# A change to a kernel

A Trainium2 kernel in raw Bass. Each change is traced through the code before it is run; then its result is given, and at the end why.

## The inputs

From the reference program:

~~~python
D_MODEL = 1024
BATCH = 1
SEQ = 1024
DEPTH = 1
DEC_BATCH = 8
DEC_SEQ = 8
PAST_LEN = 2048
PAGE_SIZE = 128
N_HEADS = 8
NOPE_DIM = 64
ROPE_DIM = 32
V_HEAD = 64
Q_LORA = 384
KV_LORA = 256
ATTN_WIDTH = N_HEADS * V_HEAD
CONV_CH = 512
CONV_K = 31
IN_WIDTH = Q_LORA + KV_LORA + ROPE_DIM + 2 * CONV_CH
MIX_WIDTH = ATTN_WIDTH + CONV_CH
D_FF = ((8 * D_MODEL // 3 + 255) // 256) * 256
PLE_DIM = 256
ROPE_THETA = 10000.0
Q_BLOCK = 128
EPS = 1e-6
NEG_INF = -1e30
SCALE = 1.0 / math.sqrt(NOPE_DIM + ROPE_DIM)
kernel_name = "hymba_conformer_mla_decoder_step"
F32 = jnp.float32
_drawn_inputs = setup_inputs
def setup_inputs(seed: int = 0) -> dict:
    key = jax.random.key(seed)
    ks = iter(jax.random.split(key, 48))
    def nrm(shape, scale=1.0):
        return jax.random.normal(next(ks), shape, F32) * scale
    def gain(n):
        return 1.0 + nrm((DEPTH, n), 0.05)
    n_pages = PAST_LEN // PAGE_SIZE
    n_used = DEC_BATCH * n_pages
    n_pool = n_used + n_used // 4
    page_table = jax.random.permutation(next(ks), n_pool)[:n_used].reshape(DEC_BATCH, n_pages).astype(jnp.int32)
    return {
        "x_prompt": nrm((BATCH, SEQ, D_MODEL)),
        "x_sample": nrm((DEC_BATCH, DEC_SEQ, D_MODEL)),
        "cache_ckv": nrm((DEPTH, n_pool, PAGE_SIZE, KV_LORA)),
        "cache_kpe": nrm((DEPTH, n_pool, PAGE_SIZE, ROPE_DIM)),
        "state_conv": nrm((DEPTH, DEC_BATCH, CONV_K - 1, CONV_CH), 0.5),
        "page_table": page_table,
        "p_prompt": nrm((DEPTH, BATCH, SEQ, PLE_DIM)),
        "p_sample": nrm((DEPTH, DEC_BATCH, DEC_SEQ, PLE_DIM)),
        "norm_mix": gain(D_MODEL),
        "w_in": nrm((DEPTH, D_MODEL, IN_WIDTH), D_MODEL ** -0.5),
        "q_lora_norm": gain(Q_LORA),
        "w_uq": nrm((DEPTH, Q_LORA, N_HEADS * (NOPE_DIM + ROPE_DIM)), Q_LORA ** -0.5),
        "kv_norm": gain(KV_LORA),
        "w_uk": nrm((DEPTH, KV_LORA, N_HEADS * NOPE_DIM), KV_LORA ** -0.5),
        "w_uv": nrm((DEPTH, KV_LORA, N_HEADS * V_HEAD), KV_LORA ** -0.5),
        "q_nope_norm": gain(NOPE_DIM),
        "k_nope_norm": gain(NOPE_DIM),
        "q_pe_norm": gain(ROPE_DIM),
        "k_pe_norm": gain(ROPE_DIM),
        "conv_w": nrm((DEPTH, CONV_K, CONV_CH), CONV_K ** -0.5),
        "conv_b": nrm((DEPTH, CONV_CH), 0.02),
        "conv_ln_g": gain(CONV_CH),
        "conv_ln_b": nrm((DEPTH, CONV_CH), 0.02),
        "norm_out_attn": gain(ATTN_WIDTH),
        "norm_out_conv": gain(CONV_CH),
        "w_out": nrm((DEPTH, MIX_WIDTH, D_MODEL), MIX_WIDTH ** -0.5),
        "norm_ffn": gain(D_MODEL),
        "w_gate": nrm((DEPTH, D_MODEL, D_FF), D_MODEL ** -0.5),
        "w_up": nrm((DEPTH, D_MODEL, D_FF), D_MODEL ** -0.5),
        "w_down": nrm((DEPTH, D_FF, D_MODEL), D_FF ** -0.5),
        "norm_ple": gain(D_MODEL),
        "w_ple_gate": nrm((DEPTH, D_MODEL, D_MODEL), D_MODEL ** -0.5),
        "w_ple_proj": nrm((DEPTH, PLE_DIM, D_MODEL), PLE_DIM ** -0.5),
    }
def setup_inputs(seed=0):
    import zlib
    import numpy as np
    out = dict(_drawn_inputs(seed))
    spreads = {}
    factors = {'q_pe_norm': 6.385,
     'conv_ln_b': 5.203,
     'norm_ple': 8.0,
     'q_nope_norm': 4.556,
     'k_nope_norm': 3.422}
    for name, (base, spread) in spreads.items():
        noise = np.random.default_rng([zlib.crc32(name.encode()), seed]).standard_normal(out[name].shape)
        drawn = base * np.exp(spread * noise) if base else spread * noise
        out[name] = __import__('jax').numpy.asarray(drawn.astype(out[name].dtype))
    for name, factor in factors.items():
        out[name] = (out[name] * factor).astype(out[name].dtype)
    return out
~~~

## The kernel

This version passes the check below. Parts that the changes do not touch are left out, as marked.

~~~python
from contextlib import ExitStack, contextmanager
import numpy as np
import concourse.bass as bass
from concourse import mybir
P = 128
DM = 1024
SEQ = 1024
NSEQ, TQ = 8, 8
NS = NSEQ * TQ
PAST, PAGE = 2048, 128
NPAGE = PAST // PAGE
NH, DN, DR, DV = 8, 64, 32, 64
DQ = DN + DR
QL, KL = 384, 256
CC, CK = 512, 31
# ... lines 16 to 18 left out
PLE = 256
# ... lines 20 to 22 left out
TILES = SEQ // P
NT = TILES + 1
NTOK = SEQ + NS
KC = DM // P
LC = KL // P
CCH = CC // P
HALF = 512
# ... lines 30 to 32 left out
DN_SAMPLE = {"P1": 0, "P2": 0, "P3": 1}
# ... lines 34 to 81 left out
LATW = QL + KL + DR
LAT = QL // P + LC
ZCOLS = ((0, QL), (QL, KL + DR))
# ... lines 85 to 90 left out
CW = NH // 2 * DN + 2 * QC
# ... lines 92 to 104 left out
COLS = {}
# ... lines 106 to 112 left out
    def link(self, ins):
        self.n += 1
        ins.then_inc(self.sem, 1)
        self.eng.wait_ge(self.sem, self.base + self.n)
    @contextmanager
    def loop(self, count, per):
        before = self.n
# ... lines 120 to 124 left out
def build(nc, A, O):
    ctx = ExitStack()
    with ctx:
        ctx.enter_context(nc.allow_non_contiguous_dma("weights by slices, gains broadcast"))
        def sb(name, shape, dt=F32):
            return ctx.enter_context(nc.sbuf_tensor(name, shape, dt))
        def sem(name):
            return ctx.enter_context(nc.semaphore(name))
        ident = sb("ident", [P, P])
        mhalf = sb("mhalf", [P, 4 * NH])
        gcol = sb("gcol", [P, NCOL])
        unit_out = sb("unit_out", [1, 3])
        stats = sb("stats", [P, 184])
# ... lines 138 to 148 left out
        act1_late = late("act1_late", N2, NTOK, F32)
        v5_late = late("v5_late", N2 + NTOK, TH, F32)
        B22_late = late("B22_late", N2 + NTOK + TH + 25, N2, F32R)
        w_pp_late = late_pair("w_pp_late", N2 + NTOK + TH + 25, PLE // P * DM)
        xn4_late = late("xn4_late", N2, DM, F32)
        causal = sb("causal", [P, P])
        self_mask = sb("self_mask", [NS, NS])
        inv_n = sb("inv_n", [P, 3])
        eps_n = sb("eps_n", [P, 3 * NH])
        with nc.sbuf_tensor("prob_s", [P, 2, 512], F32) as prob_s:
            pass
        g_q = sb("g_q", [P, QL])
        g_kv = sb("g_kv", [P, KL])
        g_kpe = sb("g_kpe", [P, DR])
        gq_col = sb("gq_col", [P, 1])
        gk_col = sb("gk_col", [P, 1])
        g_qpe = sb("g_qpe", [P, DR])
        ckvn = sb("ckvn", [P, KL])
        rope = sb("rope", [P, NT, DR])
        tapw = sb("tapw", [P, CCH, CK])
        table = sb("table", [1, NSEQ * NPAGE], I32)
        w_uv = sb("w_uv", [P, LC, NH * DV])
        qT_s = sb("qT_s", [DQ, NH, NS])
        kT_s = sb("kT_s", [DQ, NH, NS])
        with nc.sbuf_tensor("wo_hi7", [P, DM], F32R) as wo_hi7:
            pass
        w_uk = sb("w_uk", [P, LC, NH * DN])
        with nc.sbuf_tensor("wo_hi6", [P, DM], F32R) as wo_hi6:
            pass
        glu_s = sb("glu_s", [P, CCH, NSEQ, HIST + TQ])
        arena_cols = 50560
        with nc.sbuf_tensor("arena", [P, arena_cols], F32) as arena:
            pass
        def window(name, at, shape, dt):
            n = int(np.prod(shape))
            with ExitStack() as places:
                if at:
                    places.enter_context(nc.sbuf_tensor(name + "_before", [P, at], F32))
                w = places.enter_context(nc.sbuf_tensor(name, [P, n], dt))
            v = w[:, :]
            if len(shape) == 2:
                v = v.rearrange("p (a b) -> p a b", b=shape[1])
            if len(shape) == 3:
                v = v.rearrange("p (a b c) -> p a b c", b=shape[1], c=shape[2])
            return v
        class Region:
            def __init__(self, start):
                self.at = start
            def take_window(self, name, *shape):
                at = self.at
                self.take(*shape)
                return window(name, at, shape, F32)
            def take_split(self, name, *shape):
                at = self.at
                self.take(*shape)
                part = window(name, at, shape, F32R)
                return part.bitcast(F32), part
            def take(self, *shape, rows=P):
                n = int(np.prod(shape))
                v = arena[0:rows, self.at:self.at + n]
                self.at += n
                assert self.at <= arena_cols, (self.at, arena_cols)
                if len(shape) == 2:
                    v = v.rearrange("p (a b) -> p a b", b=shape[1])
                if len(shape) == 3:
                    v = v.rearrange("p (a b c) -> p a b c", b=shape[1], c=shape[2])
                if len(shape) == 4:
                    v = v.rearrange("p (a b c d) -> p a b c d", b=shape[1], c=shape[2], d=shape[3])
                return v
        R = Region(0)
        hA_hi, hA_hi_r = R.take_split("hA_hi", KC, NTOK)
        lo_at = R.at
        _, hA_lo_r = R.take_split("hA_lo", KC, NTOK)
        scr_at = R.at
        R = Region(0)
        qT = R.take(NH, TILES, P, rows=DQ)
        rt = R.take(4, NH, DR // 2)
        assert R.at <= lo_at
        R = Region(lo_at)
        kT = R.take(NH, TILES, P, rows=DQ)
        kh = R.take(NH, DQ)
        assert R.at <= scr_at + QL
        R = Region(scr_at)
        cqn = R.take(QL)
        prod = R.take(YQ, TQ, CK)
        kr = R.take(NT, DR)
        kn = R.take(DR)
        rk = R.take(4, DR // 2)
        y0_at = scr_at + 1280
        assert R.at <= y0_at
        R = Region(scr_at)
        tap_rows = R.take(CC)[0:CK, :]
        gain_rows = R.take(P)[0:NCOL, :]
        R = Region(y0_at)
        y0 = R.take(SEQ)
        y_s = R.take(CCH, NSEQ, TQ)
        glu_start = R.at
        glu = R.take(CCH, HIST + SEQ)
        shared_end = R.at
        R = Region(shared_end)
        wl_hi, wl_hi_r = R.take_split("wl_hi", KC, LATW)
        at = R.at
        wl_raw = R.take_window("wl_raw", KC, LATW)
        _, wl_lo_r = Region(at).take_split("wl_lo", KC, LATW)
        ring_at = R.at
        gw_hi, gw_hi_r, gw_raw, gw_lo_r = [], [], [], []
        for i in range(2):
            hi, hi_r = R.take_split(f"gw_hi{i}", KC, 2, P)
            at = R.at
            gw_raw.append(R.take_window(f"gw_raw{i}", KC, 2, P))
            gw_lo_r.append(Region(at).take_split(f"gw_lo{i}", KC, 2, P)[1])
            gw_hi.append(hi)
            gw_hi_r.append(hi_r)
        x_in = [R.take(DM) for _ in range(4)]
        hist = [x_in[1][:, 0:CC], x_in[2][:, 0:CC]]
        g_mix = R.take(DM)
        sig = [R.take(448), R.take(448)]
        gout = R.take(2, CC)
        glu_new = R.take(CCH, NS)
        one_row, gain_row = sig[0][0:1, 0:P], gout[0:1, :, :].rearrange("p a n -> p (a n)")
        EPS_AT = 183
        R = Region(ring_at)
        cT_hi, cT_hi_r = R.take_split("cT_hi", LAT, NTOK)
        _, cT_lo_r = R.take_split("cT_lo", LAT, NTOK)
        wq_hi, wq_hi_r = R.take_split("wq_hi", QL // P, NH * DQ)
        at = R.at
        wq_raw = R.take_window("wq_raw", QL // P, NH * DQ)
        _, wq_lo_r = Region(at).take_split("wq_lo", QL // P, NH * DQ)
        R = Region(shared_end)
# ... lines 278 to 283 left out
        wk_lo_r = [r for _, r in kv_split[LC:2 * LC]]
        wv_hi, wv_hi_r = zip(*kv_split[2 * LC:3 * LC])
        wv_lo_r = [r for _, r in kv_split[3 * LC:4 * LC]]
        R = Region(b_keep_end - 2 * CC)
# ... lines 288 to 291 left out
        R = Region(b_keep_end)
# ... lines 293 to 296 left out
        R = Region(0)
        pages1, kpe1 = R.take(NPAGE + 1, KL + 1), R.take(NPAGE, DR)
        s_tok = [R.take(NPAGE + 1, NS), R.take(NPAGE + 1, NS)]
        q_bd = R.take(NSEQ, 4, NS)
# ... lines 301 to 303 left out
        R = Region(b_keep_end)
        p_tok = R.take(NPAGE + 1, NS)
        pT_hi, pT_hi_r = zip(*(R.take_split(f"pT_hi{i}", 2 * LC, P) for i in range(2)))
        _, pT_lo_r = zip(*(R.take_split(f"pT_lo{i}", 2 * LC, P) for i in range(2)))
        kpeT = R.take(P)
# ... lines 309 to 324 left out
        _, cw_lo_r = R.take_split("cw_lo", LC, 2, CW)
# ... lines 326 to 332 left out
        R = Region(lo_at + TILES * NH * P)
# ... lines 334 to 338 left out
        R = Region(s_self_end)
        k_hi = [[R.take_split(f"k_hi1{hp}", SEQ) for hp in range(2)]]
        q_hi = [[[Region(spare[2 * hp + a]).take_split(f"q_hi1{hp}{a}", 512) for a in range(2)] for hp in range(2)]]
        R = Region(cw_end)
# ... lines 343 to 346 left out
        R = Region(0)
        x2 = R.take(NT, DM)
        assert R.at <= s_low_end
        R = Region(NT * DM)
        _, wo_hi01 = R.take_split("wo_hi01", 2, DM)
        assert R.at == s_low_end
        w_out = R.take_window("w_out", KC, DM)
        _, wo_lo_r = Region(s_low_end).take_split("wo_lo", KC, DM)
        w_out_end = R.at
        R = Region(w_out_end)
        raw_at = R.at
        w_raw = [R.take_window("w_raw0", 2, KC, P), R.take_window("w_raw1", 2, KC, P)]
        _, wo_hi23 = Region(w_out_end + 2 * DM).take_split("wo_hi23", 2, DM)
# ... lines 360 to 372 left out
        R = Region(h_end)
        xn2 = R.take(DM)
        assert R.at >= s_self_end
        _, wo_hi5 = R.take_split("wo_hi5", DM)
        assert R.at <= cw_end
        R = Region(cw_end)
        mixn = R.take(DM)
        m_hi, m_hi_r = R.take_split("m_hi", KC, P)
        _, m_lo_r = R.take_split("m_lo", KC, P)
        _, wo_hi4 = R.take_split("wo_hi4", DM)
        assert R.at <= kpe_end - NPAGE * DR
        R = Region(kpe_end - NPAGE * DR)
        conv_n = R.take(CC)
        ln_b = R.take(CC)
        R = Region(cw_end - CC)
# ... lines 388 to 400 left out
        for name, at in (("S3", NT * DM), ("A22", NT * DM + DM), ("A11", s_low_end), ("A12", s_low_end + DM), ("S4", s_low_end + 2 * DM),
                         ("S2", s_low_end + 3 * DM), ("S1", s_low_end + 4 * DM)):
# ... lines 403 to 430 left out
        R = Region(s_low_end)
# ... lines 432 to 440 left out
        R = Region(b_keep_end + 3 * N2)
        sg = R.take(DM)
        R = Region(h_end)
        y_out = [R.take(DM), R.take(DM)]
        R = Region(act_at)
        p_in = [R.take(PLE), R.take(PLE)]
        p_hi, p_hi_r = R.take_split("p_hi", PLE // P, P)
        _, p_lo_r = R.take_split("p_lo", PLE // P, P)
        xn4 = xn4_late
        ps = ctx.enter_context(nc.psum_tensor("ps", [P, 8, 512], F32))
        S = {}
        def s_(name):
            if name not in S:
                S[name] = sem(name)
            return S[name]
# ... lines 456 to 477 left out
        def nmax_of(g, k):
            _, _, i, hp = unit_of(g, k)
# ... lines 480 to 501 left out
        def OUT_COLS(b):
            n, q = NH // 2 * DN, QC
            return (slice(0, n), slice(n, n + q)) if b % 2 == 0 else (slice(q, n + q), slice(0, q))
        K0, PT_BANK, PE_BANK, O_BANK = 0, 4, 6, 7
        KPE_AT = CW - QC
        def KPE_BANK(b, q):
            return K0 + 3 if 4 * b + q < 4 * NSEQ - 1 else K0 + 1
        def QKV(i, n):
            return n if i == 0 else 3 * i - 1 + n
        def rows_of(t):
            return P if t < TILES else NS
        def nt_act(act, stage, n, src, rows, col, scratch):
            nc.scalar.activation(scratch[0:rows, :], src, ACT.Square,
                                 accum_out=st(col)[0:rows]).then_inc(s_(stage + "_sumsq"), 1)
        def nt_dve_mean(dve, stage, n, rows, col):
            dve.wait_ge(s_(stage + "_sumsq"), n)
            nc.vector.tensor_scalar(st(col + 1)[0:rows], st(col)[0:rows], 1.0 / DM, EPS, ALU.mult,
                                    ALU.add).then_inc(s_(stage + "_ms"), 1)
        def nt_dve_scale(dve, stage, n, src, rows, col, out):
            dve.wait_ge(s_(stage + "_rstd"), n)
            nc.vector.tensor_scalar(out[0:rows, :], src, st(col + 2)[0:rows], None,
                                    ALU.mult).then_inc(s_(stage + "_xn"), 1)
        def nt_pool(pool, stage, n, rows, col):
            pool.wait_ge(s_(stage + "_ms"), n)
            nc.gpsimd.tensor_tensor(st(col + 2)[0:rows], st(col + 1)[0:rows], mhalf[0:rows, 0:1],
                                    ALU.pow).then_inc(s_(stage + "_rstd"), 1)
        def nt_pe(pe, stage, n, rows, src, bank):
            pe.wait_ge(s_(stage + "_xn"), n)
            for k in range(KC):
                last = nc.tensor.transpose(ps[:, bank + k // 4, (k % 4) * P:(k % 4) * P + rows],
                                           src[0:rows, k * P:(k + 1) * P], ident[0:rows, 0:rows])
            last.then_inc(s_(stage + "_xT"), 1)
        def nt_dve_gain(dve, stage, n, rows, bank, gain, out):
# ... lines 535 to 583 left out
        Z_BANK = [4 - 2 * (t % 2) for t in range(TILES)] + [0]
# ... lines 585 to 587 left out
        def _(sp):
# ... lines 589 to 591 left out
            def load_gw(c, s):
                for u in range(2):
                    c0 = LATW + u * CC + c * P
                    sp.dma_start(gw_raw[s][:, :, u, :], win_v[:, :, c0:c0 + P]).then_inc(s_(f"gate_loaded{s}"), 16)
            load_x(0)
            load_x(1)
            sp.dma_start(gw_raw[0][:, :, 1, :], win_v[:, :, LATW + CC:LATW + CC + P]).then_inc(s_("first_loaded"), 16)
            for k in (slice(0, KC // 2), slice(KC // 2, KC)):
                sp.dma_start(gw_raw[0][:, k, 0, :], win_v[:, k, LATW:LATW + P]).then_inc(s_("gate_loaded0"), 16)
            load_x(2)
            for name in COLS:
                c0, k = COLS[name]
                sp.dma_start(gain_rows[c0:c0 + k, :], A[name][0].rearrange("(k p) -> k p", p=P)).then_inc(s_("consts"), 16)
# ... lines 605 to 613 left out
            sp.dma_start(wl_raw, win_v[:, :, 0:LATW]).then_inc(s_("wl_loaded"), 16)
# ... lines 615 to 679 left out
            def store_act(g, s):
# ... lines 681 to 683 left out
                else:
                    sp.dma_start(act_mid[bass.ds(g, 1), 1:3].rearrange("a b p n -> p (a b) n"),
                                 act_v[1][:, 0:SEQ].rearrange("p (b n) -> p b n", n=HALF)).then_inc(s_("act_stored1"), 16)
                sp.dma_start(act_s_mid[bass.ds(g, 1), s].rearrange("a p n -> (a p) n"), act_v[s][:, SEQ:NTOK]).then_inc(s_(f"act_stored{s}"), 16)
# ... lines 688 to 711 left out
            sp.wait_ge(s_("sc_done"), 4 * NSEQ)
# ... lines 713 to 811 left out
        def _(pool):
# ... lines 813 to 850 left out
            def stat_qk(i):
                r = rows_of(SEQ_TILES[i])
                pool.wait_ge(s_("qk_sums"), 2 * i + 1)
                ch.link(nc.gpsimd.tensor_tensor(st(132, 16)[0:r], st(108, 16)[0:r], eps_n[0:r, 0:16], ALU.add))
                power(st(156, 16)[0:r], st(132, 16)[0:r], 16).then_inc(s_("rstd_qk"), 1)
                pool.wait_ge(s_("qk_sums"), 2 * i + 2)
                ch.link(nc.gpsimd.tensor_tensor(st(148, 8)[0:r], st(124, 8)[0:r], eps_n[0:r, 16:24], ALU.add))
                power(st(172, 8)[0:r], st(148, 8)[0:r], 8).then_inc(s_("rstd_qk"), 1)
            def k_rope(i):
# ... lines 860 to 864 left out
                nc.gpsimd.tensor_copy(kh[0:r, :, DN:DQ], kr[0:r, t, :].unsqueeze(1).to_broadcast([r, NH, DR])).then_inc(s_("khr_ready"), 1)
            def taps_sample(i):
# ... lines 867 to 869 left out
                g = glu_s[:, c, b0:b0 + YQ, 0:TQ]
                rows = bass.AP(tensor=g.tensor, offset=g.offset, ap=[list(d) for d in g.ap] + [[1, CK]])
                w = tapw[:, c, :].unsqueeze(1).unsqueeze(1).to_broadcast([P, YQ, TQ, CK])
                nc.gpsimd.tensor_tensor(prod, rows, w, ALU.mult).then_inc(s_("ys_prod"), 1)
            for t in range(2, NT):
                stat_x(t)
            for i in range(4):
                pool.wait_ge(s_("w_high"), W_HIGH(f"wl{i}"))
                k = slice(2 * i, 2 * i + 2)
                nc.gpsimd.tensor_tensor(wl_lo_r[:, k, :], wl_raw[:, k, :], wl_hi[:, k, :], ALU.subtract).then_inc(s_("w_low_pool"), 1)
            stat_z(0)
            pool.wait_ge(s_("hist_ready"), 2)
            for i in range(1, NT):
                stat_z(i)
                if 4 <= i <= 6:
# ... lines 885 to 887 left out
                    if i == 6:
                        low.then_inc(s_("w_low_pool"), 1)
# ... lines 890 to 932 left out
            def low_q(b):
                pool.wait_ge(s_("w_high"), W_HIGH(f"cq{b}"))
                nc.gpsimd.tensor_tensor(cq(cw_lo_r, b), q_of(b), cq(cw_hi, b), ALU.subtract).then_inc(s_("w_low_pool"), 1)
# ... lines 936 to 941 left out
            nc.gpsimd.memset(q_bd, 0.0).then_inc(s_("self_place"), 1)
            nc.gpsimd.tensor_tensor(ident2, ident[:, 0:NS], ident[:, NS:2 * NS], ALU.add).then_inc(s_("self_place"), 1)
            def ln_pool(n, rows):
                pool.wait_ge(s_("var_ready"), n)
                nc.gpsimd.tensor_tensor(st(6)[0:rows], st(7)[0:rows], mhalf[0:rows, 0:1], ALU.pow).then_inc(s_("rstd_ln"), 1)
            def mix_pool(n, rows):
                pool.wait_ge(s_("msm_ready"), n)
                nc.gpsimd.tensor_tensor(st(22, 2)[0:rows], st(20, 2)[0:rows], mhalf[0:rows, 0:2], ALU.pow).then_inc(s_("rstd_m"), 1)
# ... lines 950 to 997 left out
            def low_pg(i, k):
                nc.gpsimd.tensor_tensor(w_pg_lo_r[i][:, k, :], w_pg[i][:, k, :], w_pg_hi[i][:, k, :], ALU.subtract).then_inc(s_("w_low_pool"), 1)
            def low_pp(k):
                nc.gpsimd.tensor_tensor(w_pp_lo_r[:, k, :], w_pp[:, k, :], w_pp_hi[:, k, :], ALU.subtract).then_inc(s_("w_low_pool"), 1)
# ... lines 1002 to 1012 left out
        def _(act):
            ch = Chain(act, s_("act_own"))
            act.dma_start(gain_row, A["norm_mix"][0].unsqueeze(0)).then_inc(s_("g_mix_loaded"), 16)
            def square_x(t):
# ... lines 1017 to 1020 left out
                nc.scalar.activation(y0[0:r, :], x_in[t % 4][0:r, :], ACT.Square, accum_out=st(t)[0:r]).then_inc(s_("row_sumsq"), 1)
# ... lines 1022 to 1040 left out
            def high_wl(i):
                act.wait_ge(s_("wl_loaded"), 16)
                k = slice(2 * i, 2 * i + 2)
                nc.scalar.activation(wl_hi_r[:, k, :], wl_raw[:, k, :], ACT.Copy).then_inc(s_("w_high"), 1)
# ... lines 1045 to 1083 left out
            act.dma_start(rope[:, 0:TILES, :], A["rope"][0:SEQ, :].rearrange("(t p) n -> p t n", p=P)).then_inc(s_("gains"), 16)
            act.dma_start(rope[0:NS, TILES, :], A["rope"][SEQ:NTOK, :]).then_inc(s_("gains"), 16)
# ... lines 1086 to 1096 left out
            sigmoid(6)
            high_gw(3)
            for j in range(7, NU):
                sigmoid(j)
            def square_z(i):
                r, b, z = rows_of(SEQ_TILES[i]), Z_BANK[i], 27 + 3 * i
                act.wait_ge(s_("z_done"), i + 1)
                if i >= 1:
                    act.wait_ge(s_("row_sumsq"), NT + i)
                else:
                    act.wait_ge(s_("hist_ready"), 1)
                if i == NT - 2:
# ... lines 1109 to 1112 left out
                nc.scalar.activation(ps[0:r, d + 1, KL:KL + DR], ps[0:r, b + 1, KL:KL + DR], ACT.Square,
# ... lines 1114 to 1201 left out
            def expo(g, k):
                c, _, i, hp = unit_of(g, k)
# ... lines 1204 to 1212 left out
            def long_copy(k):
                _, _, i, hp = unit_of(1, k)
                act.wait_ge(s_("pt_done"), turned(1, k))
                nc.scalar.activation(pT_long(hp, i), ps[:, 6, 0:(i - 3) * P].rearrange("p (j c) -> p j c", c=P), ACT.Copy).then_inc(s_("ptB_ready"), 1)
            def short_act(k):
                c, _, i, hp = unit_of(0, k)
# ... lines 1219 to 1260 left out
            def page_square(b, g):
# ... lines 1262 to 1266 left out
                if b >= 1:
                    act.wait_ge(s_("sc_used"), 4 * (b - 1) + g // 4 + 1)
                nc.scalar.activation(ksq[n % 2].rearrange("p (a n) -> p a n", a=2), ps[:, bank:bank + 2, kc], ACT.Square)
                nc.scalar.activation(s_raw[:, g, :].rearrange("p (a n) -> p a n", a=2), ps[:, bank:bank + 2, qc], ACT.Copy).then_inc(s_("ksq_ready"), 1)
            def kpe_copy(b, q):
                act.wait_ge(s_("kpT_done"), 4 * b + q + 1)
                nc.scalar.activation(kpeT, ps[:, KPE_BANK(b, q), KPE_AT:KPE_AT + P], ACT.Copy).then_inc(s_("kpT_ready"), 1)
# ... lines 1274 to 1545 left out
        def _(dve):
# ... lines 1547 to 1551 left out
            def low_x(t):
# ... lines 1553 to 1556 left out
                nc.vector.tensor_tensor(hA_lo_r[:, :, c], src, hA_hi[:, :, c], ALU.subtract).then_inc(s_("token_split"), 1)
# ... lines 1558 to 1572 left out
            def taps(count):
                for _ in range(count):
                    c, k = next(tap_list, (None, None))
                    if c is None:
                        return
                    if k == 0:
                        if c >= 1:
                            dve.wait_ge(s_("y_ready_c"), c)
                        dve.wait_ge(s_("glu_ready"), 1 + max(j for j, (cc, _) in enumerate(UNITS) if cc <= c))
                        ins = nc.vector.tensor_scalar(y_of(c), glu[:, c, 0:SEQ], tapw[:, c, 0:1], gcol[:, c + COLS["conv_b"][0]:c + COLS["conv_b"][0] + 1],
                                                      ALU.mult, ALU.add)
                    else:
                        ins = nc.vector.scalar_tensor_tensor(y_of(c), glu[:, c, k:k + SEQ], tapw[:, c, k:k + 1], y_of(c), ALU.mult, ALU.add)
                    if k == CK - 1:
                        ins.then_inc(s_("y_ready_c"), 1)
                    else:
                        ch.link(ins)
            def sum_sample(i):
# ... lines 1591 to 1594 left out
                nc.vector.tensor_scalar(out, out, gcol[:, c + COLS["conv_b"][0]:c + COLS["conv_b"][0] + 1], None, ALU.add).then_inc(s_("ys_summed"), 1)
# ... lines 1596 to 1606 left out
            nc.vector.tensor_copy(tapw[:, :, :], ps[:, CONST_BANK, 32:32 + CCH * CK].rearrange("p (c k) -> p c k", k=CK)).then_inc(s_("consts_ready"), 1)
# ... lines 1608 to 1650 left out
            def latents(i):
# ... lines 1652 to 1657 left out
                b, z = Z_BANK[i], 81 + 3 * i
                nc.vector.scalar_tensor_tensor(cqn[r, :], ps[r, b, 0:QL], st(z)[r], g_q[r, :], ALU.mult, ALU.mult)
                ch.link(nc.vector.scalar_tensor_tensor(kn[r, :], ps[r, b + 1, KL:KL + DR], st(z + 2)[r], g_kpe[r, :], ALU.mult, ALU.mult))
                nc.vector.scalar_tensor_tensor(ckvn[r, :], ps[r, b + 1, 0:KL], st(z + 1)[r], g_kv[r, :], ALU.mult, ALU.mult).then_inc(s_("lat_ready"), 1)
                rotate(kr[r, t, 0:HD2], kr[r, t, HD2:DR], kn[r, 0:HD2], kn[r, HD2:DR], rope[r, t, 0:HD2], rope[r, t, HD2:DR],
                       *(rk[r, j, :] for j in range(4))).then_inc(s_("kpe_ready"), 1)
            def low_c(i):
# ... lines 1665 to 1670 left out
                last.then_inc(s_("token_split"), 1)
            dve.wait_ge(s_("gains"), 16 * 8)
            dve.wait_ge(s_("pool_consts"), 2)
            dve.wait_ge(s_("consts_ready"), 1)
            ch.link(nc.vector.tensor_tensor(gq_col[0:DN, :], gq_col[0:DN, :], gk_col[0:DN, :], ALU.mult))
            ch.link(nc.vector.tensor_scalar(gq_col[0:DN, :], gq_col[0:DN, :], SCALE * DN, None, ALU.mult))
            ch.link(nc.vector.tensor_scalar(g_qpe[:, :], g_qpe[:, :], SCALE * DR ** 0.5, None, ALU.mult))
            def low_kv(hi, lo, w, name):
                dve.wait_ge(s_("w_high"), W_HIGH(name))
                for k in range(LC):
                    last = nc.vector.tensor_tensor(lo[k], w[:, k, :], hi[k], ALU.subtract)
                last.then_inc(s_("w_low_dve"), 1)
            taps(2)
            latents(0)
            taps(2)
            for i in range(1, NT):
                if i == NT - 1:
                    low_kv(wk_hi, wk_lo_r, w_uk, "wk")
                    low_c(i - 1)
                    latents(i)
                    continue
# ... lines 1692 to 1695 left out
                if i < NT - 2:
                    taps(2)
# ... lines 1698 to 1707 left out
            def rope_q(i):
# ... lines 1709 to 1712 left out
                ch.link(nc.vector.tensor_tensor(part, part, g_qpe[r, :].unsqueeze(1).to_broadcast([n, NH, DR]), ALU.mult))
# ... lines 1714 to 1734 left out
            dve.wait_ge(s_("z_done"), NT)
# ... lines 1736 to 1756 left out
            nc.vector.tensor_tensor(s_self[0:NS, :, :, :].rearrange("p h b q -> p h (b q)"),
                                    ps[0:NS, 2, :].rearrange("p (h n) -> p h n", h=NH),
                                    self_mask[:, :].unsqueeze(1).to_broadcast([NS, NH, NS]), ALU.add).then_inc(s_("self_ready"), 1)
            dve.wait_ge(s_("self_ready"), 1)
            def row_max(g, k):
                dve.wait_ge(s_("scores_done"), seq_of(g, k) + 1)
                if g == 0:
# ... lines 1764 to 1767 left out
                    nc.vector.tensor_tensor_reduce(out=row, in0=row, in1=short_mask[:, 4 * P - cols:4 * P], scale=-1.0, scalar=3e38,
                                                   op0=ALU.add, op1=ALU.min, accum_out=nmax_of(g, k)).then_inc(s_("nmax_ready"), 1)
# ... lines 1770 to 1781 left out
            def wide_copy(k):
                _, _, i, hp = unit_of(1, k)
                dve.wait_ge(s_("ptA_done"), k + 1)
                nc.vector.tensor_copy(pT_wide(hp, i), ps[:, 5, :].rearrange("p (j c) -> p j c", c=P)).then_inc(s_("ptA_ready"), 1)
            def short_dve(k):
                c, _, i, hp = unit_of(0, k)
# ... lines 1788 to 1815 left out
            def max_three(b, s):
                dve.wait_ge(s_("sc_used"), 4 * b + 3)
# ... lines 1818 to 1829 left out
            def out_lat(b, s):
# ... lines 1831 to 1834 left out
                ch.link(nc.vector.tensor_tensor(st(104), st(102), st(103), ALU.add))
# ... lines 1836 to 1843 left out
            def quad(b, s, q):
                dve.wait_ge(s_("rstdk_ready"), NSTAT * b + (q + 1 if q < 3 else NSTAT))
                dve.wait_ge(s_("sc_done"), 4 * b + q + 1)
                ch.link(nc.vector.tensor_tensor(s_part, s_raw[:, 4 * q:4 * q + 4, :].rearrange("p g (h q) -> p g h q", q=TQ),
                                                rstd_k[:, 4 * q:4 * q + 4, :].unsqueeze(3).to_broadcast([P, 4, NH, TQ]), ALU.mult))
                nc.vector.tensor_tensor(s_tok[s][:, 4 * q:4 * q + 4, :], s_part.rearrange("p g h q -> p g (h q)"),
                                        ps[:, PE_BANK, 0:4 * NS].rearrange("p (g n) -> p g n", n=NS), ALU.add).then_inc(s_("sc_used"), 1)
            def last_quad(b, s):
                quad(b, s, 3)
                ch.link(nc.vector.tensor_copy(s_tok[s][:, NPAGE, :].rearrange("p (h q) -> p h q", q=TQ),
                                              s_self[:, :, bass.ds(b, 1), :].rearrange("p h a q -> p (h a) q")))
                dve.wait_ge(s_("sc_used"), 4 * b + 4)
                col_max(b, s)
# ... lines 1857 to 1878 left out
            def variance(i):
                r = slice(0, rows_of(OUT_TILES[i]))
                dve.wait_ge(s_("var_sumsq"), i + 1)
                nc.vector.tensor_scalar(st(7)[r], st(24)[r], 1.0 / CC, EPS, ALU.mult, ALU.add).then_inc(s_("var_ready"), 1)
            def layer_norm(i):
# ... lines 1884 to 1888 left out
                nc.vector.tensor_tensor(conv_n[r, :], conv_n[r, :], ln_b[r, :], ALU.add).then_inc(s_("ln_ready"), 1)
            def mix_stat(i):
                r = slice(0, rows_of(OUT_TILES[i]))
                dve.wait_ge(s_("mix_sumsq"), i + 1)
                nc.vector.tensor_scalar(st(20, 2)[r], st(16, 2)[r], 1.0 / CC, EPS, ALU.mult, ALU.add).then_inc(s_("msm_ready"), 1)
# ... lines 1894 to 1917 left out
            def gain_h(i):
# ... lines 1919 to 1922 left out
                for b in range(2):
                    for th, at, r0, r1 in h_pieces(i):
                        rows = ps[:, 4 + b, :].rearrange("p (k c) -> p k c", c=P)[:, :, r0:r1]
# ... lines 1926 to 1940 left out
            def seq_dve(b, s, prev):
                for g in range(NPAGE):
# ... lines 1943 to 1953 left out
                    for g0, g1 in STAT_PAGES:
                        if g == g1 - 1:
                            dve.wait_ge(s_("ksum_done"), NPAGE * b + g + 1)
                            nc.vector.tensor_scalar(ms_k[:, g0:g1, :], ms_k[:, g0:g1, :], 1.0, DN * EPS,
                                                    ALU.mult, ALU.add).then_inc(s_("msk_ready"), 1)
# ... lines 1959 to 2074 left out
            def result(out, bank, add):
                nc.vector.tensor_tensor(two(out), bank_pair(bank), two(add), ALU.add).then_inc(s_("c_done"), 1)
# ... lines 2077 to 2149 left out
            def act_sums(g):
# ... lines 2151 to 2153 left out
                nc.vector.tensor_tensor(act_sum[:, 0, :], halves[0][:, 1, :], halves[1][:, 1, :], ALU.add).then_inc(s_("sum_ready"), 1)
# ... lines 2155 to 2232 left out
            def last_act_sums():
# ... lines 2234 to 2236 left out
                nc.vector.tensor_tensor(act_sum[:, 0, :], halves[0][:, 1, :], halves[1][:, 1, :], ALU.add).then_inc(s_("sum_ready"), 1)
# ... lines 2238 to 2243 left out
            def part_h4(j, b):
# ... lines 2245 to 2247 left out
                rows = ps[:, b, :].rearrange("p (k c) -> p k c", c=P)[:, :, 0:n]
# ... lines 2249 to 2258 left out
            def gated(j, h, count):
# ... lines 2260 to 2263 left out
                nc.vector.tensor_tensor(y_out[s][r, w], sg[r, w], x2[r, t, w], ALU.add).then_inc(s_("y_ready"), 1)
# ... lines 2265 to 2267 left out
            def add_sample(p):
                rows, w = slice(0, NS), slice(DN_SAMPLE[p] * HALF, (DN_SAMPLE[p] + 1) * HALF)
                dve.wait_ge(s_("dn_done"), DN_DONE[p, "s"])
                ch.link(nc.vector.tensor_tensor(x2[rows, TILES, w], x2[rows, TILES, w], ps[rows, DN_S_BANK[p], :], ALU.add))
                nc.vector.tensor_tensor(x2[rows, TILES, w], x2[rows, TILES, w], ps[NS:P, DN_S_BANK[p], :], ALU.add).then_inc(s_("dn_evac"), 1)
# ... lines 2273 to 2314 left out
            for j, t in enumerate(PLE_TILES):
# ... lines 2316 to 2320 left out
                if t == TILES:
# ... lines 2322 to 2324 left out
                    nc.vector.tensor_tensor(sg[0:NS, :], sg[0:NS, :], ps[0:NS, 3:5, :].rearrange("p a n -> p (a n)"), ALU.add).then_inc(s_("s_done"), 1)
# ... lines 2326 to 2338 left out
        def _(pe):
            ch = Chain(pe, None)
            mm, tr = nc.tensor.matmul, nc.tensor.transpose
# ... lines 2342 to 2346 left out
            def pair_mm(out, left, right, start, stop):
                mm(out, left, right[0], start=start, stop=False)
                return mm(out, left, right[1], start=False, stop=stop)
# ... lines 2350 to 2354 left out
            def turn_x(t):
                r = rows_of(t)
                pe.wait_ge(s_("a_xn"), t + 1)
                if t == 3:
                    pe.wait_ge(s_("consts_ready"), 1)
                elif t >= 2:
                    pe.wait_ge(s_("token_split"), {2: 1, 4: 3}.get(t, t))
# ... lines 2362 to 2370 left out
            def high_first(j, u, between=(), behind=(), side=False):
# ... lines 2372 to 2375 left out
                if X_BANK[3] in (GLU_BANK[j], GLU_BANK[j] + 1):
                    pe.wait_ge(s_("token_split"), 4)
# ... lines 2378 to 2390 left out
                pe.wait_ge(s_("token_split"), GTILES[b])
# ... lines 2392 to 2394 left out
            def unit(j, u):
                c, b = UNITS[j]
                at, n = GBLOCKS[b]
                if u == 1:
                    pe.wait_ge(s_("w_low_dve"), 1 if c == 0 else c + 2)
                    pe.wait_ge(s_("token_split"), GTILES[b])
# ... lines 2401 to 2434 left out
                unit(j, 1)
                unit(j, 0)
            def latent(i):
                t, r = SEQ_TILES[i], rows_of(SEQ_TILES[i])
                if i == 0:
                    pe.wait_ge(s_("w_low_pool"), 4)
                if i < 2:
                    pe.wait_ge(s_("glu_ready"), NU - 1)
                else:
                    pe.wait_ge(s_("lat_ready"), i - 1)
                c = slice(t * P, t * P + r)
                for b, (c0, n) in enumerate(ZCOLS):
                    for k in range(KC):
                        last = split_mm(ps[0:r, Z_BANK[i] + b, 0:n], (hA_hi_r[:, k, c], hA_lo_r[:, k, c]),
                                        (wl_hi_r[:, k, c0:c0 + n], wl_lo_r[:, k, c0:c0 + n]), start=(k == 0), stop=(k == KC - 1))
                last.then_inc(s_("z_done"), 1)
            def turn_c(i):
                r = rows_of(SEQ_TILES[i])
                pe.wait_ge(s_("lat_ready"), i + 1)
                if i >= 1:
                    pe.wait_ge(s_("token_split"), NT + i)
# ... lines 2456 to 2463 left out
            for c in range(CCH):
                tr(ps[0:HIST, GOUT_BANK, c * P:(c + 1) * P], glu[:, c, SEQ:SEQ + HIST], ident[:, :])
# ... lines 2466 to 2471 left out
            def expand_q(i):
                t, r = SEQ_TILES[i], rows_of(SEQ_TILES[i])
                c = slice(t * P, t * P + r)
                pe.wait_ge(s_("token_split"), NT + i + 1)
                if i == 0:
                    pe.wait_ge(s_("w_low_pool"), 5)
                    pe.wait_ge(s_("lat_ready"), NT - 1)
                else:
                    pe.wait_ge(s_("qk_copied"), 2 * i - 1)
                for a in range(2):
                    e = slice(a * QL, (a + 1) * QL)
# ... lines 2483 to 2493 left out
            def turn_qk(i):
# ... lines 2495 to 2507 left out
                else:
                    pe.wait_ge(s_("token_split"), 2 * NT)
# ... lines 2510 to 2664 left out
            def kpe_T(b, q):
                out = ps[:, KPE_BANK(b, q), KPE_AT:KPE_AT + P]
                tr(out, kpe[b % 2][:, 4 * q:4 * q + 4, :].rearrange("p g r -> p (g r)"), ident[:, :]).then_inc(s_("kpT_done"), 1)
            def page_K(b, g):
                n = NPAGE * b + g
                if g == 0:
                    pe.wait_ge(s_("w_low_pool"), 5 + b + 1)
                if n == 0:
                    pe.wait_ge(s_("o_evac"), NH)
                if n == 1:
                    pe.wait_ge(s_("yT_ready"), 2)
                pe.wait_ge(s_("clo_ready"), n // 2 + 1)
                if n >= 2:
# ... lines 2678 to 2680 left out
                for a in range(2):
                    for k in range(LC):
                        c, w = n % 2 * LC + k, W_COLS(b)
                        last = split_mm(ps[:, K0 + 2 * (n % 2) + a, 0:CW - QC], (pT_hi_r[n // 2 % 2][:, c, :], pT_lo_r[n // 2 % 2][:, c, :]),
                                        (cw_hi_r[:, k, a, w], cw_lo_r[:, k, a, w]), start=(k == 0), stop=(k == LC - 1))
                last.then_inc(s_("k_done"), 1)
            def kpe_scores(b, q):
                if 4 * b + q >= 1:
                    pe.wait_ge(s_("sc_used"), 4 * b + q)
                if b == 0 and q == 0:
                    pe.wait_ge(s_("abs_ready"), 4)
                pe.wait_ge(s_("kpT_ready"), 4 * b + q + 1)
                mm(ps[:, PE_BANK, 0:4 * NS], kpeT, q_bd[:, b, :, :].rearrange("p g n -> p (g n)"), start=True, stop=True).then_inc(s_("sc_done"), 1)
            def m_T(i):
                r = rows_of(OUT_TILES[i])
                if i >= 1:
                    pe.wait_ge(s_("m_hT"), 2 * i)
                else:
# ... lines 2699 to 2706 left out
            def wout(i, ks):
# ... lines 2708 to 2710 left out
                for k in ks:
# ... lines 2712 to 2715 left out
                    for h in range(2):
                        if r == NS:
                            last = pair_mm(ps[:, OUT[i % 2] + h, :], m_hi_r[:, k, :], (wo_hi_r[k][:, h * HALF:(h + 1) * HALF], wo_lo_r[:, k, h * HALF:(h + 1) * HALF]),
                                           start=(k == 0), stop=(k == KC - 1))
                            continue
# ... lines 2721 to 2753 left out
            def max_T(b):
                pe.wait_ge(s_("mpart_ready"), b + 1)
                mm(ps[0:NS, O_BANK, 0:P], m_part, ident[:, :], start=True, stop=True).then_inc(s_("max_done"), 1)
            def max_B(b):
                pe.wait_ge(s_("mrow_ready"), b + 1)
                mm(ps[:, O_BANK, P:P + NS], m_row[0:NS, :], ident[0:NS, 0:NS], start=True, stop=True).then_inc(s_("max_done"), 1)
# ... lines 2760 to 2899 left out
            for i, (p, k) in enumerate(DN_STEPS):
# ... lines 2901 to 2908 left out
                if p == "P2" and k == 0:
# ... lines 2910 to 2913 left out
                    continue
# ... lines 2915 to 2929 left out
            for j, t in enumerate(PLE_TILES):
# ... lines 2931 to 2938 left out
                for k in range(KC):
                    if k % 4 == 0:
                        pe.wait_ge(s_("h4_split"), 2 * j + k // 4 + 1)
                    if j == 0 and k % 2 == 0:
                        if k < KC // 2:
                            pe.wait_ge(s_("w_low_pool"), 5 + NSEQ + k + 2)
                        else:
                            pe.wait_ge(s_("w_low_pool"), 5 + NSEQ + PLE // P + k + 2)
                    left = (h4_hi_r[:, k, 0:r], h4_lo_r[:, k, 0:r])
                    right = (w_pg_hi_r[k // 4][:, k % 4, :], w_pg_lo_r[k // 4][:, k % 4, :])
                    for h in range(2):
                        w = slice(h * HALF, (h + 1) * HALF)
                        if t == TILES:
                            last = pair_mm(ps[:, 3 + h, :], h4_hi_r[:, k, :], (right[0][:, w], right[1][:, w]), start=(k == 0), stop=(k == KC - 1))
                        else:
                            last = split_mm(ps[0:r, 3 + h, :], left, (right[0][:, w], right[1][:, w]), start=(k == 0), stop=(k == KC - 1))
                last.then_inc(s_("pg_done"), 1)
                if j + 1 < NT:
                    nt_pe(pe, "c", NT + j + 2, rows_of(PLE_TILES[j + 1]), xn4, 0)
                pe.wait_ge(s_("ppT_ready"), j + 1)
                if j == 0:
                    pe.wait_ge(s_("w_low_pool"), 5 + NSEQ + KC // 2 + PLE // P)
                    pe.wait_ge(s_("dn_evac"), len(DN_TILES))
                else:
                    pe.wait_ge(s_("y_ready"), j)
                left = [(p_hi_r[:, k, 0:r], p_lo_r[:, k, 0:r]) for k in range(PLE // P)]
                for h in range(2):
                    w = slice(h * HALF, (h + 1) * HALF)
                    for k in range(PLE // P):
                        last = split_mm(ps[0:r, 5 + h, :], left[k], (w_pp_hi_r[:, k, w], w_pp_lo_r[:, k, w]), start=(k == 0), stop=(k == PLE // P - 1))
# ... lines 2969 to 2976 left out
_OUTS = [(1, SEQ, DM), (NSEQ, TQ, DM), (1, 1, SEQ, KL), (1, 1, SEQ, DR), (1, 1, HIST, CC),
         (1, NSEQ, TQ, KL), (1, NSEQ, TQ, DR), (1, NSEQ, HIST, CC)]
def rope_rows():
    pos = np.concatenate([np.arange(SEQ), np.tile(PAST + np.arange(TQ), NSEQ)]).astype(np.float32)
    inv = (np.float32(1.0) / np.power(np.float32(10000.0), np.arange(0, DR, 2, dtype=np.float32) / np.float32(DR))).astype(np.float32)
# ... lines 2982 to 3000 left out
~~~

## The check

Each version is built for the chip and then run in the instruction-level simulator with its race detector on. The run must end, and the outputs must be finite and agree with the reference within bounds. A version can fail by a data race, a semaphore race, a deadlock, NaN or inf, wrong values, a read of memory that it has not written, or a refusal by the build. The simulator fills memory that was never written with NaN and refuses most reads of bytes that still belong to an earlier tile.

## Change 1, to the kernel above

~~~diff
--- before.py
+++ after.py
@@ -504,6 +504,7 @@
             return (slice(0, n), slice(n, n + q)) if b % 2 == 0 else (slice(q, n + q), slice(0, q))
         K0, PT_BANK, PE_BANK, O_BANK = 0, 4, 6, 7
         KPE_AT = CW - QC
+        SC_AT = KPE_AT + P
         def KPE_BANK(b, q):
             return K0 + 3 if 4 * b + q < 4 * NSEQ - 1 else K0 + 1
         def QKV(i, n):
@@ -1847,7 +1848,7 @@
                 ch.link(nc.vector.tensor_tensor(s_part, s_raw[:, 4 * q:4 * q + 4, :].rearrange("p g (h q) -> p g h q", q=TQ),
                                                 rstd_k[:, 4 * q:4 * q + 4, :].unsqueeze(3).to_broadcast([P, 4, NH, TQ]), ALU.mult))
                 nc.vector.tensor_tensor(s_tok[s][:, 4 * q:4 * q + 4, :], s_part.rearrange("p g h q -> p g (h q)"),
-                                        ps[:, PE_BANK, 0:4 * NS].rearrange("p (g n) -> p g n", n=NS), ALU.add).then_inc(s_("sc_used"), 1)
+                                        ps[:, K0:K0 + 4, SC_AT:SC_AT + NS], ALU.add).then_inc(s_("sc_used"), 1)
             def last_quad(b, s):
                 quad(b, s, 3)
                 ch.link(nc.vector.tensor_copy(s_tok[s][:, NPAGE, :].rearrange("p (h q) -> p h q", q=TQ),
@@ -2690,7 +2691,10 @@
                 if b == 0 and q == 0:
                     pe.wait_ge(s_("abs_ready"), 4)
                 pe.wait_ge(s_("kpT_ready"), 4 * b + q + 1)
-                mm(ps[:, PE_BANK, 0:4 * NS], kpeT, q_bd[:, b, :, :].rearrange("p g n -> p (g n)"), start=True, stop=True).then_inc(s_("sc_done"), 1)
+                for g in range(4):
+                    rows = slice(g * DR, (g + 1) * DR)
+                    last = mm(ps[:, K0 + g, SC_AT:SC_AT + NS], kpeT[rows, :], q_bd[rows, b, g, :], start=True, stop=True)
+                last.then_inc(s_("sc_done"), 1)
             def m_T(i):
                 r = rows_of(OUT_TILES[i])
                 if i >= 1:
~~~

### Trace

1. The hunks, in order.
- Hunk 1 adds `SC_AT = KPE_AT + P`, a PSUM column.
- Hunk 2 (DVE, `quad`) moves the score read from bank 6 (`PE_BANK`), columns 0:256, to banks 0..3 (`K0:K0+4`), columns `SC_AT:SC_AT+NS`. The output `s_tok` and the `sc_used` increment stay.
- Hunk 3 (PE, `kpe_scores`) turns one matmul with K=128 into four with K=32, one per bank `K0+g`. One `sc_done` increment sits on the last.

2. Does the column range fit the bank? `s_raw[:, g, :]` holds NS=64 values, viewed as two halves and filled from `qc` in two banks, so QC is 32. `CW = NH // 2 * DN + 2 * QC` is 320, `KPE_AT` is 288 and `SC_AT` is 416. The scores end at 480, under 512. `page_K` writes columns 0:288 and `kpe_T` 288:416, so no printed bytes of this phase overlap them.

3. Are the values the same? `kpe_T` puts partition `g*32+r` of `kpeT` in page g of the quad. The old product with `q_bd[:, b, :, :]` kept page g separate only because `q_bd`, zeroed by the pool's memset, is block diagonal. Rows `g*DR:(g+1)*DR` of column block g are the nonzero block, so K=32 gives the same sum. The DVE operand becomes [P, 4, 64], matching `s_tok` and `s_part`. It has one PSUM input, which is legal.

4. Are the matmuls legal? Both operands start at partition 0, 32, 64 or 96, which the Trainium skill on TensorE lists as tile positions. The four row tiles write four different banks, so row tiles do not meet in one bank. The same page states that matmuls complete in program order, so `sc_done` on the fourth covers all four.

5. Do the start flags harm an accumulation? `page_K` runs the k loop of one bank to `stop` before the next bank, and each score is a single start/stop matmul. A later `start` from `page_K` in bank 0 clears bits, not score data. This closes on the PE's order and the disjoint columns.

6. Do the counts still meet? `sc_done` rises once per quad, to 32 in all, as `sp.wait_ge(s_("sc_done"), 4 * NSEQ)` needs. `quad` waits for `4 * b + q + 1`, and `kpe_scores` waits for `sc_used` at `4*b+q` before rewriting. The score bytes are protected from the next scores and no new wait cycle appears.

7. Who else uses banks 0..3 while DVE reads them? `page_K` for page n writes banks `K0 + 2 * (n % 2) + a`: an even page uses 0 and 1, an odd page 2 and 3. For b=0, q=0 the scores fill all four banks and `sc_done` becomes 1. DVE then does the linked multiply and reads banks 0..3, incrementing `sc_used` to 1 only at its end. Page n=4 writes banks 0 and 1, and page 5 writes 2 and 3. Does `page_K(0, 4)` wait for `sc_used` 1? Its printed waits are `clo_ready` 3 and, for n>=2, lines left out. Those served a program in which DVE read scores from bank 6, with K banks drained by ACT through `ksq_ready`; their content is not assumed.

8. Could ACT order it indirectly? `page_square` waits for `sc_used` only `if b >= 1`, and at `4*(b-1) + g//4 + 1`, the same quad of the previous sequence. For b=1, g=4 that is 2, whereas the quad just scored has to reach 4. So a page's ACT drain does not imply that the latest score read is over. Its own reads of `ps[:, bank:bank+2, kc]` and `qc` use the same banks as the DVE read, on all partitions.

9. Do disjoint columns save it? The Trainium skill on PSUM says that two engines on one bank and quadrant collide even at different addresses, reads against reads included. The DVE read spans all 128 partitions of four banks, so a PE write or ACT read of any K bank meets it.

10. Other places: `kpe_T` for the next quad writes bank 3 and `kpe_copy` reads it on ACT. Neither printed body waits for the preceding `sc_used`. For the last quad, `KPE_BANK` leaves bank 3 for bank 1, while scores now touch banks 2 and 3 too; the users there are left out.

11. Weighing: arithmetic, shape and counts hold. The fault is the unordered access of the K banks by DVE against ACT and PE. Step 8 is visible in print for ACT against DVE; the PE side rests partly on hidden lines. The forecast is a PSUM bank conflict, met around the first quads, ahead of any wrong value.

Verdict before the run: it fails with a data race (chance of passing: 11 in 100).

### Result

The version failed with a data race.

~~~text
PsumBankConflict: PSUM bank conflict (core 0): Activation READ(ps) and the earlier PE WRITE(ps) both use PSUM bank 0, partitions 0-31, and nothing orders them: the earlier instruction is PE instruction #2431 and engine Activation is only synchronized with PE instructions through #2430.
Prior Instruction I-13051 :  PE Matmult wait:S[kpT_ready]>=1 out=[dt.float32@ps_set+416:[[4096, 128], [1, 64]]] in=[dt.float32@arena_set+7057:[[50560, 32], [1, 64]], dt.float32@arena_set+36536:[[50560, 32], [1, 128]]] start_tensor_calc=True stop_tensor_calc=True tile_size=(32, 128) tile_position=(0, 0) 
Current Instruction I-5519 : ACT Activation wait:S[ksum_done]>=5 out=[dt.float32@arena_set+36664:[[50560, 128], [1, 512]]] in=[dt.float32@ps_set:[[4096, 128], [512, 2], [1, 256]], 0, 1, 0] func=ActivationFunctionType.Square 
~~~

## Why change 1 failed

Another version passed the same check. Against the failing version (the hunks that bear on the fault; 15 others are left out):

~~~diff
--- before.py
+++ after.py
@@ -504,7 +511,6 @@
             return (slice(0, n), slice(n, n + q)) if b % 2 == 0 else (slice(q, n + q), slice(0, q))
         K0, PT_BANK, PE_BANK, O_BANK = 0, 4, 6, 7
         KPE_AT = CW - QC
-        SC_AT = KPE_AT + P
         def KPE_BANK(b, q):
             return K0 + 3 if 4 * b + q < 4 * NSEQ - 1 else K0 + 1
         def QKV(i, n):
@@ -1848,7 +1868,7 @@
                 ch.link(nc.vector.tensor_tensor(s_part, s_raw[:, 4 * q:4 * q + 4, :].rearrange("p g (h q) -> p g h q", q=TQ),
                                                 rstd_k[:, 4 * q:4 * q + 4, :].unsqueeze(3).to_broadcast([P, 4, NH, TQ]), ALU.mult))
                 nc.vector.tensor_tensor(s_tok[s][:, 4 * q:4 * q + 4, :], s_part.rearrange("p g h q -> p g (h q)"),
-                                        ps[:, K0:K0 + 4, SC_AT:SC_AT + NS], ALU.add).then_inc(s_("sc_used"), 1)
+                                        ps[:, PE_BANK, 0:4 * NS].rearrange("p (g n) -> p g n", n=NS), ALU.add).then_inc(s_("sc_used"), 1)
             def last_quad(b, s):
                 quad(b, s, 3)
                 ch.link(nc.vector.tensor_copy(s_tok[s][:, NPAGE, :].rearrange("p (h q) -> p h q", q=TQ),
@@ -2691,10 +2716,7 @@
                 if b == 0 and q == 0:
                     pe.wait_ge(s_("abs_ready"), 4)
                 pe.wait_ge(s_("kpT_ready"), 4 * b + q + 1)
-                for g in range(4):
-                    rows = slice(g * DR, (g + 1) * DR)
-                    last = mm(ps[:, K0 + g, SC_AT:SC_AT + NS], kpeT[rows, :], q_bd[rows, b, g, :], start=True, stop=True)
-                last.then_inc(s_("sc_done"), 1)
+                mm(ps[:, PE_BANK, 0:4 * NS], kpeT, q_bd[:, b, :, :].rearrange("p g n -> p (g n)"), start=True, stop=True).then_inc(s_("sc_done"), 1)
             def m_T(i):
                 r = rows_of(OUT_TILES[i])
                 if i >= 1:
~~~

The message pairs a PE write with a later ACT read in PSUM bank 0, quadrant 0. The write is the first new score matmul: `ps[:, K0 + g, SC_AT:SC_AT + NS]` with g=0, column 416, waiting `kpT_ready` 1, so b=0, q=0. The read is the `page_square` Square over columns 0:256 of banks 0 and 1. Its `ksum_done` 5 fits page 6 (likely).

ACT is synchronized with PE only through #2430, and the score is #2431. Likely #2430 ends that page's K products: PE goes straight on to the score while ACT squares the bank. The waits in `kpe_scores` for q=0 (`abs_ready`, `kpT_ready`) name no drain of bank 0, and nothing makes ACT wait for the score. The `sc_used` wait in `kpe_scores`, skipped at b=0, q=0, orders the new scores after DVE's previous score read, not after ACT's square of the page just computed.

The deciding rule, from the skill page on PSUM and enforced by the message, is that two engines may not touch one bank and quadrant at once, disjoint columns included. A chip would be harmed when they overlap: `PSUM_COLLISION` and wrong read data.

The repair returns write and read to `PE_BANK`, bank 6, apart from banks 0 to 3, which also protected the earlier passing kernel. That cures this pair. The 15 hunks left out are not judged here.

The trace in hindsight. Step 9 decided it: disjoint columns do not save a shared bank.

Step 11 is false in naming the fault: "the unordered access of the K banks by DVE against ACT and PE". The reported pair is the PE score write against the ACT square; DVE is not in it. Steps 7 to 9 follow the DVE read, and step 6 weighs only `sc_done` and `sc_used`, so the new write was never tested against ACT's drain.

Step 7 rested on left-out waits of `page_K`, as it said. The DVE conflicts of steps 7 to 10 were not run to a report; the passing version lacks them, since `quad` reads bank 6. The reported column 416 confirms `SC_AT` of step 2, and the tile size (32, 128) fits the K=32 row tiles of step 4.

To carry over. When a result moves into free columns of PSUM banks that another engine drains, check the new write, and not just its reader, for an order against every drain of those banks, in each bank and quadrant.
